# A change to a kernel

A Trainium2 kernel in Tile. Each change is traced through the code before it is run; then its result is given, and at the end why.

## The inputs

From the reference program:

~~~python
D_MODEL = 1024
BATCH = 1
SEQ = 2048
DEPTH = 1
CHUNK = 64
GMLP_BLOCK = 128
SB_QBLOCK = 128
MIX_WIDTH = D_MODEL
WIDTH_A = MIX_WIDTH // 2
WIDTH_B = MIX_WIDTH - WIDTH_A
HEAD_DIM = 64
HEADS_A = WIDTH_A // HEAD_DIM
HEADS_B = WIDTH_B // HEAD_DIM
IN_WIDTH = 3 * WIDTH_A + 4 * WIDTH_B
DEEPNORM_ALPHA = (2 * DEPTH) ** 0.25
DEEPNORM_BETA = (8 * DEPTH) ** -0.25
LN_EPS = 1e-5
kernel_name = "hybrid_gmlp_stickbreaking_deepnorm_adaln"
_first_inputs = setup_inputs
_narrow_inputs = setup_inputs
_drawn_inputs = setup_inputs
def setup_inputs(seed: int = 0) -> dict:
    key = jax.random.key(seed)
    ks = jax.random.split(key, 12)
    f32 = jnp.float32
    x = jax.random.normal(ks[0], (BATCH, SEQ, D_MODEL), f32)
    c = jax.random.normal(ks[1], (BATCH, D_MODEL), f32)
    w_ada = jax.random.normal(ks[2], (DEPTH, D_MODEL, 3 * D_MODEL), f32) * (0.1 * D_MODEL ** -0.5)
    b_ada = jax.random.normal(ks[3], (DEPTH, 3 * D_MODEL), f32) * 0.02
    w_in = jax.random.normal(ks[4], (DEPTH, D_MODEL, IN_WIDTH), f32) * D_MODEL ** -0.5
    ln_v_g = 1.0 + 0.02 * jax.random.normal(ks[5], (DEPTH, WIDTH_A), f32)
    ln_v_b = 0.02 * jax.random.normal(ks[6], (DEPTH, WIDTH_A), f32)
    w_spatial = jax.random.normal(ks[7], (DEPTH, HEADS_A, GMLP_BLOCK, GMLP_BLOCK), f32) * GMLP_BLOCK ** -0.5
    b_spatial = 1.0 + 0.02 * jax.random.normal(ks[8], (DEPTH, HEADS_A, GMLP_BLOCK), f32)
    w_out = jax.random.normal(ks[9], (DEPTH, MIX_WIDTH, D_MODEL), f32) * (MIX_WIDTH ** -0.5 * DEEPNORM_BETA)
    ln_g = 1.0 + 0.02 * jax.random.normal(ks[10], (DEPTH, D_MODEL), f32)
    ln_b = 0.02 * jax.random.normal(ks[11], (DEPTH, D_MODEL), f32)
    return {"x": x, "c": c, "w_ada": w_ada, "b_ada": b_ada, "w_in": w_in,
            "ln_v_g": ln_v_g, "ln_v_b": ln_v_b, "w_spatial": w_spatial, "b_spatial": b_spatial,
            "w_out": w_out, "ln_g": ln_g, "ln_b": ln_b}
def setup_inputs(seed=0):
    import zlib
    import numpy as np
    out = dict(_first_inputs(seed))
    spreads = {}
    factors = {'b_ada': 4.771,
     'ln_v_g': 8.0,
     'ln_v_b': 8.0,
     'b_spatial': 8.0,
     'ln_g': 2.923,
     'ln_b': 2.83}
    for name, (base, spread) in spreads.items():
        noise = np.random.default_rng([zlib.crc32(name.encode()), seed]).standard_normal(out[name].shape)
        drawn = base * np.exp(spread * noise) if base else spread * noise
        out[name] = __import__('jax').numpy.asarray(drawn.astype(out[name].dtype))
    for name, factor in factors.items():
        out[name] = (out[name] * factor).astype(out[name].dtype)
    return out
def setup_inputs(seed=0):
    out = dict(_narrow_inputs(seed))
    wider = {'ln_v_g': 6.09, 'ln_v_b': 5.61, 'b_spatial': 5.46, 'ln_g': 3.28, 'ln_b': 3.29}
    for name, times in wider.items():
        mean = out[name].mean()
        out[name] = (mean + times * (out[name] - mean)).astype(out[name].dtype)
    return out
def setup_inputs(seed=0):
    import zlib
    import numpy as np
    out = dict(_drawn_inputs(seed))
    spreads = {}
    factors = {}
    for name, (base, spread) in spreads.items():
        noise = np.random.default_rng([zlib.crc32(name.encode()), seed]).standard_normal(out[name].shape)
        drawn = base * np.exp(spread * noise) if base else spread * noise
        out[name] = __import__('jax').numpy.asarray(drawn.astype(out[name].dtype))
    for name, factor in factors.items():
        out[name] = (out[name] * factor).astype(out[name].dtype)
    return out
~~~

## The kernel

This version passes the check below.

~~~python
import math
from contextlib import ExitStack
import concourse.bass as bass
import concourse.tile as tile
from concourse import mybir
from concourse.masks import make_identity
from concourse._compat import with_exitstack
F32 = mybir.dt.float32
F32R = mybir.dt.float32r
AF = mybir.ActivationFunctionType
ALU = mybir.AluOpType
PSUM = bass.MemoryType.PSUM
DRAM = bass.MemoryType.DRAM
P = 128
D = 1024
S = 2048
NB = D // P
CH = 512
NC = S // CH
H = 8
HD = 64
WA = 512
EPS = 1e-5
ALPHA = 2.0 ** 0.25
GC2 = 1.0 / 0.044715
GSC = 2.0 * math.sqrt(2.0 / math.pi) * 0.044715
ZSC = 1.0 / math.sqrt(HD)
NEG = -(2.0 ** 100)
G_U, G_VA, G_ZA, G_Q, G_K, G_VB, G_ZB = range(7)
@with_exitstack
def layer_kernel(ctx: ExitStack, tc: tile.TileContext, x, c, w_ada, b_ada, w_in, ln_v_g, ln_v_b,
                 w_spatial, b_spatial, w_out, ln_g, ln_b, out):
    nc = tc.nc
    x = x[0]
    c = c[0]
    w_ada = w_ada[0]
    b_ada = b_ada[0]
    w_in = w_in[0]
    w_out = w_out[0]
    out = out[0]
    const = ctx.enter_context(tc.tile_pool(name="const", bufs=1))
    dram = ctx.enter_context(tc.tile_pool(name="dram", bufs=1, space=DRAM))
    k_d = [dram.tile([H, 2, HD, CH], F32, name=f"k_d{i}") for i in range(NC)]
    q_d = [dram.tile([H, HD, 2, CH], F32, name=f"q_d{i}") for i in range(NC)]
    v_d = [dram.tile([H, 4, P, P], F32, name=f"v_d{i}") for i in range(NC)]
    zb_d = [dram.tile([4, P, CH], F32, name=f"zb_d{i}") for i in range(NC)]
    ht_d = [dram.tile([NB, P, 2, CH], F32, name=f"ht_d{i}") for i in range(NC)]
    gm_d = [dram.tile([P, 4, WA], F32, name=f"gm_d{i}") for i in range(NC)]
    ma_d = [dram.tile([P, 2, 4, CH], F32, name=f"ma_d{i}") for i in range(NC)]
    mb_d = [dram.tile([P, 2, 4, CH], F32, name=f"mb_d{i}") for i in range(NC)]
    wo_d = dram.tile([NB, P, 2, D], F32, name="wo_d")
    def split(hi, lo, src, eng=None):
        if eng == "act":
            nc.scalar.copy(hi, src)
        else:
            nc.vector.tensor_copy(hi, src)
        nc.vector.tensor_tensor(lo, src, hi.bitcast(F32), op=ALU.subtract)
    mhalf = const.tile([P, 1], F32, name="mhalf")
    nc.vector.memset(mhalf, -0.5)
    def rstd(dst, var):
        nc.gpsimd.tensor_scalar(dst, var, EPS, None, op0=ALU.add)
        nc.gpsimd.tensor_tensor(dst, dst, mhalf, op=ALU.pow)
    ident = const.tile([P, P], F32, name="ident")
    make_identity(nc, ident)
    ident_r = const.tile([P, P], F32R, name="ident_r")
    nc.vector.tensor_copy(ident_r, ident)
    ones = const.tile([P, P], F32, name="ones")
    nc.vector.memset(ones, 1.0)
    mask_f = const.tile([P, P], F32, name="mask_f")
    nc.gpsimd.memset(mask_f, 0.0)
    nc.gpsimd.affine_select(mask_f, mask_f, pattern=[[-1, P]], compare_op=ALU.is_gt, fill=NEG,
                            base=0, channel_multiplier=1)
    mask_r = const.tile([P, P], F32R, name="mask_r")
    nc.vector.tensor_copy(mask_r, mask_f)
    zero = const.tile([P, 1], F32, name="zero")
    nc.vector.memset(zero, 0.0)
    c_t = const.tile([P, NB], F32, name="c_t")
    nc.sync.dma_start(c_t, c.rearrange("(b p) -> p b", p=P))
    mod_t = const.tile([P, 2 * NB], F32, name="mod_t")
    right = ctx.enter_context(tc.tile_pool(name="right", bufs=1, side="right"))
    ps = ctx.enter_context(tc.tile_pool(name="ps", bufs=1, space=PSUM))
    def w8(nm, shape=(P, 4, 512), dt=F32R):
        return right.tile(list(shape), dt, tag="w", bufs=8, name=nm)
    def raw4(nm, shape=(P, 2, 512)):
        return right.tile(list(shape), F32, tag="raw", bufs=3, name=nm)
    def ht4(nm, shape=(P, 2, CH), dt=F32R):
        return right.tile(list(shape), dt, tag="ht", bufs=8, name=nm)
    def r2(nm, dt=F32, shape=(P, 512)):
        return right.tile(list(shape), dt, tag="t2", bufs=6, name=nm)
    def pj(nm, shape=(P, 512)):
        return ps.tile(list(shape), F32, tag="pj", bufs=3, name=nm)
    def tr(nm, shape=(P, 512)):
        return ps.tile(list(shape), F32, tag="tr", bufs=2, name=nm)
    def zt(nm):
        return ps.tile([P, 2, CH], F32, tag="z", bufs=1, name=nm)
    def load_split(g, nm):
        ws = []
        for b4 in range(2):
            hi, lo = w8(f"wh_{nm}_{b4}"), w8(f"wl_{nm}_{b4}")
            for b2 in range(2):
                raw = raw4(f"raw_{nm}_{b4}_{b2}")
                r0 = b4 * 512 + b2 * 256
                nc.sync.dma_start(raw, w_in[r0:r0 + 256, g * 512:(g + 1) * 512].rearrange("(b p) n -> p b n", p=P))
                split(hi[:, 2 * b2:2 * b2 + 2, :], lo[:, 2 * b2:2 * b2 + 2, :], raw, "act")
            ws.append((hi, lo))
        return ws
    def load_ht(ci, nm):
        hts = []
        for b in range(NB):
            ht = ht4(f"ht_{nm}_{ci}_{b}")
            nc.sync.dma_start(ht.bitcast(F32), ht_d[ci][b])
            hts.append(ht)
        return hts
    def proj_nat(acc, hts, ws, t):
        sl = slice(t * P, (t + 1) * P)
        for b in range(NB):
            hh, hl = hts[b][:, 0, sl], hts[b][:, 1, sl]
            wh, wl = ws[b // 4][0][:, b % 4, :], ws[b // 4][1][:, b % 4, :]
            nc.tensor.matmul(acc, hh, wh, start=(b == 0), stop=False)
            nc.tensor.matmul(acc, hh, wl, start=False, stop=False)
            nc.tensor.matmul(acc, hl, wh, start=False, stop=(b == NB - 1))
            yield 648
    def proj_tr(acc, hts, ws, m):
        sl = slice(m * P, (m + 1) * P)
        for b in range(NB):
            hh, hl = hts[b][:, 0, :], hts[b][:, 1, :]
            wh, wl = ws[b // 4][0][:, b % 4, sl], ws[b // 4][1][:, b % 4, sl]
            nc.tensor.matmul(acc, wh, hh, start=(b == 0), stop=False)
            nc.tensor.matmul(acc, wl, hh, start=False, stop=False)
            nc.tensor.matmul(acc, wh, hl, start=False, stop=(b == NB - 1))
            yield 648
    def silu(dst, src):
        nc.scalar.activation(dst, src, AF.Sigmoid)
        nc.vector.tensor_tensor(dst, src, dst, op=ALU.mult)
    def gelu(t, dst, src):
        nc.scalar.activation(t, src, AF.Square)
        nc.vector.scalar_tensor_tensor(t, t, GC2, src, op0=ALU.add, op1=ALU.mult)
        nc.scalar.activation(t, t, AF.Sigmoid, scale=GSC)
        nc.vector.tensor_tensor(dst, src, t, op=ALU.mult)
    def store_heads(t2, dst, src, nm):
        hi, lo = t2(f"eh_{nm}", F32R), t2(f"el_{nm}", F32R)
        split(hi, lo, src, "act")
        for i, e in enumerate((hi, lo)):
            for hh in range(2):
                nc.sync.dma_start(dst(hh, i), e.bitcast(F32)[hh * HD:(hh + 1) * HD, :])
    def run(gen):
        for _ in gen:
            pass
    with ExitStack() as sa:
        pa = sa.enter_context(tc.tile_pool(name="pa", bufs=1))
        def p2(nm, dt=F32):
            return pa.tile([P, CH], dt, tag="t2a", bufs=6, name=nm)
        bada_t = p2("bada_t")
        nc.sync.dma_start(bada_t[:, 0:2 * NB], b_ada[0:2 * D].rearrange("(b p) -> p b", p=P))
        macc = w8("macc", (P, 2 * D), F32)
        for b in range(NB):
            wt = w8(f"wada_{b}", (P, 2 * D), F32)
            nc.sync.dma_start(wt, w_ada[b * P:(b + 1) * P, 0:2 * D])
            if b == 0:
                nc.vector.tensor_scalar(macc, wt, c_t[:, 0:1], None, op0=ALU.mult)
            else:
                nc.vector.scalar_tensor_tensor(macc, wt, c_t[:, b:b + 1], macc, op0=ALU.mult, op1=ALU.add)
        mod_ps = pj("mod_ps")
        for b in range(2 * NB):
            nc.tensor.matmul(mod_ps[:, b:b + 1], macc[:, b * P:(b + 1) * P], ones[:, 0:1], start=True, stop=True)
        nc.vector.tensor_tensor(mod_t, mod_ps[:, 0:2 * NB], bada_t[:, 0:2 * NB], op=ALU.add)
        nc.vector.tensor_scalar_add(mod_t[:, NB:2 * NB], mod_t[:, NB:2 * NB], 1.0)
        def make_ht(ci):
            hts = []
            for b2 in range(NB // 2):
                xt = pa.tile([P, 4, 256], F32, tag="xt", bufs=3, name=f"xt_{ci}_{b2}")
                nc.sync.dma_start(xt, x[ci * CH:(ci + 1) * CH, b2 * 256:(b2 + 1) * 256]
                                  .rearrange("(t p) n -> p t n", p=P))
                for i in range(2):
                    b = 2 * b2 + i
                    tp = tr(f"xT_{ci}_{b}")
                    for t in range(4):
                        nc.tensor.transpose(tp[:, t * P:(t + 1) * P], xt[:, t, i * P:(i + 1) * P], ident)
                    hf = p2(f"hf_{ci}_{b}")
                    nc.scalar.activation(hf, tp, AF.Identity, bias=mod_t[:, b:b + 1],
                                         scale=mod_t[:, NB + b:NB + b + 1])
                    ht = pa.tile([P, 2, CH], F32R, tag="hta", bufs=12, name=f"hta_{ci}_{b}")
                    split(ht[:, 0, :], ht[:, 1, :], hf)
                    nc.sync.dma_start(ht_d[ci][b], ht.bitcast(F32))
                    hts.append(ht)
            return hts
        def prep_out():
            gate = pa.tile([P, D], F32, name="gate")
            gacc = raw4("gacc", (P, D))
            for b in range(NB):
                wt = raw4(f"wgate_{b}", (P, D))
                nc.sync.dma_start(wt, w_ada[b * P:(b + 1) * P, 2 * D:3 * D])
                if b == 0:
                    nc.vector.tensor_scalar(gacc, wt, c_t[:, 0:1], None, op0=ALU.mult)
                else:
                    nc.vector.scalar_tensor_tensor(gacc, wt, c_t[:, b:b + 1], gacc, op0=ALU.mult, op1=ALU.add)
            bg = raw4("bgate", (P, D))
            nc.sync.dma_start(bg, b_ada[2 * D:3 * D].unsqueeze(0).broadcast_to([P, D]))
            for i in range(2):
                cs = slice(i * 512, (i + 1) * 512)
                gp = pj(f"gp_{i}")
                nc.tensor.matmul(gp, ones, gacc[:, cs], start=True, stop=True)
                nc.vector.scalar_tensor_tensor(gate[:, cs], gp, 1.0, bg[:, cs], op0=ALU.add, op1=ALU.add)
            for b in range(NB):
                raw = raw4(f"woraw_{b}", (P, D))
                nc.sync.dma_start(raw, w_out[b * P:(b + 1) * P, :])
                nc.vector.tensor_tensor(raw, raw, gate, op=ALU.mult)
                hi = pa.tile([P, D], F32R, tag="vt", bufs=2, name=f"woh_{b}")
                lo = pa.tile([P, D], F32R, tag="vt", bufs=2, name=f"wol_{b}")
                split(hi, lo, raw, "act")
                nc.sync.dma_start(wo_d[b][:, 0, :], hi.bitcast(F32))
                nc.sync.dma_start(wo_d[b][:, 1, :], lo.bitcast(F32))
        w_k = load_split(G_K, "k")
        hts = make_ht(0)
        w_v = load_split(G_VB, "v")
        for ci in range(NC):
            for m in range(4):
                acc = pj(f"pk_{ci}_{m}")
                run(proj_tr(acc, hts, w_k, m))
                store_heads(p2, lambda hh, i: k_d[ci][2 * m + hh, i], acc, f"k{ci}_{m}")
            if ci == NC - 1:
                w_q = load_split(G_Q, "q")
            else:
                nxt = make_ht(ci + 1)
            for m in range(4):
                acc = pj(f"pv_{ci}_{m}")
                run(proj_nat(acc, hts, w_v, m))
                vt = pa.tile([P, H, 2, HD], F32R, tag="vt", bufs=2, name=f"vt_{ci}_{m}")
                split(vt[:, :, 0, :], vt[:, :, 1, :], acc.rearrange("p (h d) -> p h d", d=HD), "act")
                nc.sync.dma_start(v_d[ci][:, m].rearrange("h p e -> p h e"),
                                  vt.bitcast(F32).rearrange("p h two d -> p h (two d)"))
            hts = nxt
            if ci == 1:
                prep_out()
        w_z = load_split(G_ZB, "z")
    at = ctx.enter_context(tc.tile_pool(name="at", bufs=1))
    def qz_chunk(ci):
        hts = load_ht(ci, "qz")
        for m in range(4):
            acc = pj(f"pq_{ci}_{m}")
            yield from proj_tr(acc, hts, w_q, m)
            store_heads(r2, lambda hh, i: q_d[ci][2 * m + hh, :, i, :], acc, f"q{ci}_{m}")
        for m in range(4):
            acc = pj(f"pz_{ci}_{m}")
            yield from proj_tr(acc, hts, w_z, m)
            sg = r2(f"sz_{ci}_{m}")
            silu(sg, acc)
            nc.sync.dma_start(zb_d[ci][m], sg)
    def gmlp_v():
        w_va = load_split(G_VA, "va")
        ws = w8("ws", (P, 2, H, P))
        ws_raw = raw4("ws_raw", (P, H, P))
        nc.sync.dma_start(ws_raw, w_spatial[0].rearrange("h i j -> i h j"))
        ws_f = raw4("ws_f", (P, H, P))
        for g in range(2):
            tp = tr(f"wsT_{g}")
            for i in range(4):
                nc.tensor.transpose(tp[:, i * P:(i + 1) * P], ws_raw[:, 4 * g + i, :], ident)
            nc.scalar.copy(ws_f[:, 4 * g:4 * g + 4, :], tp.rearrange("p (a b) -> p a b", b=P))
            yield 900
        nc.vector.memset(ws_f[64:128, :, 0:64], 0.0)
        split(ws[:, 0], ws[:, 1], ws_f)
        bs_t = const.tile([P, H], F32, name="bs_t")
        nc.sync.dma_start(bs_t, b_spatial[0].rearrange("h i -> i h"))
        lvgb = raw4("lvgb", (P, 2, WA))
        nc.sync.dma_start(lvgb[:, 0, :], ln_v_g.broadcast_to([P, WA]))
        nc.sync.dma_start(lvgb[:, 1, :], ln_v_b.broadcast_to([P, WA]))
        for ci in range(NC):
            hts = load_ht(ci, "va")
            vh, vl = w8(f"vh_{ci}", (P, 4, WA)), w8(f"vl_{ci}", (P, 4, WA))
            for t in range(4):
                acc = pj(f"pva_{ci}_{t}")
                yield from proj_nat(acc, hts, w_va, t)
                gv = r2(f"gv_{ci}_{t}")
                gelu(r2(f"gt_{ci}_{t}"), gv, acc)
                st = const.tile([P, 6], F32, tag="st6", bufs=2, name=f"st_{ci}_{t}")
                nc.vector.bn_stats(st, gv)
                mv = const.tile([P, 2], F32, tag="mv", bufs=2, name=f"mv_{ci}_{t}")
                nc.vector.bn_aggr(mv, st)
                rs = const.tile([P, 1], F32, tag="rs", bufs=2, name=f"rs_{ci}_{t}")
                rstd(rs, mv[:, 1:2])
                nc.vector.scalar_tensor_tensor(gv, gv, mv[:, 0:1], lvgb[:, 0, :], op0=ALU.subtract, op1=ALU.mult)
                nc.vector.scalar_tensor_tensor(gv, gv, rs, lvgb[:, 1, :], op0=ALU.mult, op1=ALU.add)
                split(vh[:, t, :], vl[:, t, :], gv, "act")
            mx = w8(f"mx_{ci}", (P, 4, WA), F32)
            for hp in range(H // 2):
                mp = pj(f"mp_{ci}_{hp}", (P, 2, 4, HD))
                for i in range(2):
                    h = 2 * hp + i
                    cs = slice(h * HD, (h + 1) * HD)
                    nc.tensor.matmul(mp[:, i], ws[:, 0, h, :], vh[:, :, cs], start=True, stop=False)
                    nc.tensor.matmul(mp[:, i], ws[:, 1, h, :], vh[:, :, cs], start=False, stop=False)
                    nc.tensor.matmul(mp[:, i], ws[:, 0, h, :], vl[:, :, cs], start=False, stop=True)
                    nc.scalar.activation(mx[:, :, cs], mp[:, i], AF.Identity, bias=bs_t[:, h:h + 1])
                yield 660
            nc.sync.dma_start(gm_d[ci], mx)
    def gmlp_uz():
        w_u = load_split(G_U, "u")
        w_za = load_split(G_ZA, "za")
        for ci in range(NC):
            hts = load_ht(ci, "uz")
            for t in range(4):
                mx = r2(f"mxl_{ci}_{t}")
                nc.sync.dma_start(mx, gm_d[ci][:, t, :])
                acc = pj(f"pu_{ci}_{t}")
                yield from proj_nat(acc, hts, w_u, t)
                gu = r2(f"gu_{ci}_{t}")
                gelu(gu, gu, acc)
                nc.vector.tensor_tensor(mx, mx, gu, op=ALU.mult)
                acc = pj(f"pza_{ci}_{t}")
                yield from proj_nat(acc, hts, w_za, t)
                sg = r2(f"sga_{ci}_{t}")
                silu(sg, acc)
                nc.vector.tensor_tensor(mx, mx, sg, op=ALU.mult)
                oh, ol = r2(f"oh_{ci}_{t}", F32R), r2(f"ol_{ci}_{t}", F32R)
                split(oh, ol, mx, "act")
                yield 0
                for i, o_ in enumerate((oh, ol)):
                    tp = tr(f"oT_{ci}_{t}_{i}", (P, 4, P))
                    for m in range(4):
                        nc.tensor.transpose(tp[:, m, :].bitcast(F32R), o_[:, m * P:(m + 1) * P], ident_r)
                    ot = r2(f"oTs_{ci}_{t}_{i}", F32, (P, 4, P))
                    nc.scalar.copy(ot, tp)
                    nc.sync.dma_start(ma_d[ci][:, i, :, t * P:(t + 1) * P], ot)
                    yield 224
    wo = []
    lgb = []
    def out_chunk(ci):
        if not wo:
            for b in range(NB):
                w = w8(f"wo_{b}", (P, 2, D))
                nc.sync.dma_start(w.bitcast(F32), wo_d[b])
                wo.append(w)
            for i, v in enumerate((ln_g, ln_b)):
                w = ht4(f"lgb_{i}", (P, D), F32)
                nc.sync.dma_start(w, v.broadcast_to([P, D]))
                lgb.append(w)
        for t in range(4):
            nm = f"{ci}_{t}"
            rows = slice(ci * CH + t * P, ci * CH + (t + 1) * P)
            mts = []
            for i in range(2):
                mt = ht4(f"mt_{nm}_{i}", (P, NB, P))
                for j, src in enumerate((ma_d, mb_d)):
                    nc.sync.dma_start(mt[:, 4 * j:4 * j + 4, :].bitcast(F32), src[ci][:, i, :, t * P:(t + 1) * P])
                mts.append(mt)
            xr = raw4(f"xr_{nm}", (P, D))
            nc.sync.dma_start(xr, x[rows, :])
            st = const.tile([P, 2, 6], F32, tag="st12", bufs=2, name=f"ost_{nm}")
            for i in range(2):
                cs = slice(i * 512, (i + 1) * 512)
                acc = pj(f"po_{nm}_{i}")
                for b in range(NB):
                    nc.tensor.matmul(acc, mts[0][:, b, :], wo[b][:, 0, cs], start=(b == 0), stop=False)
                    nc.tensor.matmul(acc, mts[0][:, b, :], wo[b][:, 1, cs], start=False, stop=False)
                    nc.tensor.matmul(acc, mts[1][:, b, :], wo[b][:, 0, cs], start=False, stop=(b == NB - 1))
                    yield 648
                nc.vector.scalar_tensor_tensor(xr[:, cs], xr[:, cs], ALPHA, acc, op0=ALU.mult, op1=ALU.add)
                nc.vector.bn_stats(st[:, i, :], xr[:, cs])
            mv = const.tile([P, 2], F32, tag="mv", bufs=2, name=f"omv_{nm}")
            nc.vector.bn_aggr(mv, st)
            rs = const.tile([P, 1], F32, tag="rs", bufs=2, name=f"ors_{nm}")
            rstd(rs, mv[:, 1:2])
            nc.vector.scalar_tensor_tensor(xr, xr, mv[:, 0:1], lgb[0], op0=ALU.subtract, op1=ALU.mult)
            nc.vector.scalar_tensor_tensor(xr, xr, rs, lgb[1], op0=ALU.mult, op1=ALU.add)
            nc.sync.dma_start(out[rows, :], xr)
    def a2(nm, dt=F32):
        return at.tile([P, CH], dt, tag="t2", bufs=5, name=nm)
    class Head:
        def __init__(self, ci, h):
            self.k, self.v = {}, {}
            for s_ in range(ci, -1, -1):
                self.k[s_] = at.tile([P, CH], F32R, tag="ks", bufs=6, name=f"ks_{ci}_{h}_{s_}")
                nc.sync.dma_start(self.k[s_].bitcast(F32), k_d[s_][h].rearrange("two d s -> (two d) s"))
                if s_ == ci:
                    self.q = at.tile([P, 2, CH], F32R, tag="qt", bufs=2, name=f"qt_{ci}_{h}")
                    for i in range(2):
                        nc.sync.dma_start(self.q[i * HD:(i + 1) * HD].bitcast(F32), q_d[ci][h])
                self.v[s_] = at.tile([P, 4, P], F32R, tag="vs", bufs=6, name=f"vs_{ci}_{h}_{s_}")
                nc.sync.dma_start(self.v[s_].bitcast(F32), v_d[s_][h].rearrange("b p e -> p b e"))
    heads, outs = {}, {}
    class Unit:
        def __init__(self, ci, h, g, s_, prev):
            self.ci, self.h, self.g, self.s, self.prev = ci, h, g, s_, prev
            self.nm = f"{ci}_{h}_{g}_{s_}"
            self.diag = s_ == ci
            self.wid = [P * (2 * g + 1), P * (2 * g + 2)] if self.diag else [CH, CH]
            self.size = sum(self.wid)
            self.rng = [(slice(j, j + 1), self.wid[j]) for j in range(2)] if self.diag else [(slice(0, 2), CH)]
            self.nkb = self.wid[1] // P
            self.j0 = [0 if (kb + 1) * P <= self.wid[0] else 1 for kb in range(self.nkb)]
        def load(self):
            if self.g == 0 and self.diag:
                heads[self.ci, self.h] = Head(self.ci, self.h)
        def scores(self):
            hd = heads[self.ci, self.h]
            z = zt(f"z_{self.nm}")
            for j in range(2):
                qs = slice((2 * self.g + j) * P, (2 * self.g + j + 1) * P)
                w_ = self.wid[j]
                nc.tensor.matmul(z[:, j, 0:w_], hd.q[:, 0, qs], hd.k[self.s][:, 0:w_], start=True, stop=False)
                nc.tensor.matmul(z[:, j, 0:w_], hd.q[:, 1, qs], hd.k[self.s][:, 0:w_], start=False,
                                 stop=not self.diag)
                if self.diag:
                    nc.tensor.matmul(z[:, j, w_ - P:w_], ident_r, mask_r, start=False, stop=True)
            self.kp = at.tile([P, 2, CH + 1], F32, tag="kp", bufs=2, name=f"kp_{self.nm}")
            self.sg = at.tile([P, 2, CH], F32, tag="sg", bufs=2, name=f"sg_{self.nm}")
            for js, w_ in self.rng:
                nc.scalar.activation(self.kp[:, js, 0:w_], z[:, js, 0:w_], AF.Sigmoid, scale=-ZSC)
            for js, w_ in self.rng:
                nc.scalar.activation(self.sg[:, js, 0:w_], z[:, js, 0:w_], AF.Sigmoid, scale=ZSC)
        def weights(self):
            kp, sg = self.kp, self.sg
            self.whi = at.tile([P, 2, CH], F32R, tag="whi", bufs=1, name=f"ahi_{self.nm}")
            self.wlo = at.tile([P, 2, CH], F32R, tag="wlo", bufs=1, name=f"alo_{self.nm}")
            if not self.diag:
                nc.gpsimd.tensor_copy(kp[:, :, CH:CH + 1], self.prev.kp[:, :, 0:1])
            for j in range(2):
                w_ = self.wid[j]
                if self.diag:
                    nc.gpsimd.memset(kp[:, j, w_:w_ + 1], 1.0)
                nc.vector.tensor_tensor_scan(kp[:, j, 0:w_][:, ::-1], kp[:, j, 0:w_][:, ::-1],
                                             zero.broadcast_to([P, w_]),
                                             1.0 if self.diag else self.prev.kp[:, j, 0:1],
                                             op0=ALU.mult, op1=ALU.add)
            for js, w_ in self.rng:
                nc.vector.tensor_tensor(sg[:, js, 0:w_], sg[:, js, 0:w_], kp[:, js, 1:w_ + 1], op=ALU.mult)
                split(self.whi[:, js, 0:w_], self.wlo[:, js, 0:w_], sg[:, js, 0:w_])
            self.wt = []
        def turn(self, i):
            src, tag = ((self.whi, "wth"), (self.wlo, "wtl"))[i]
            dst = at.tile([P, 4, 256], F32R, tag=tag, bufs=1, name=f"{tag}_{self.nm}")
            self.wt.append(dst)
            for k2 in range(self.nkb // 2):
                tp = tr(f"tr_{self.nm}_{tag}_{k2}", (P, 2, 256))
                for e in range(2):
                    kb = 2 * k2 + e
                    for j in range(self.j0[kb], 2):
                        nc.tensor.transpose(tp[:, e, j * P:(j + 1) * P].bitcast(F32R),
                                            src[:, j, kb * P:(kb + 1) * P], ident_r)
                if self.j0[2 * k2 + 1] == 0:
                    nc.scalar.copy(dst[:, 2 * k2:2 * k2 + 2, :], tp)
                else:
                    nc.scalar.copy(dst[:, 2 * k2, :], tp[:, 0])
                    nc.scalar.copy(dst[:, 2 * k2 + 1, P:256], tp[:, 1, P:256])
        def values(self):
            ci, h, g = self.ci, self.h, self.g
            hd = heads[ci, h]
            if self.diag:
                self.pv = ps.tile([P, 256], F32, tag="pv", bufs=1, name=f"pv_{ci}_{h}_{g}")
            else:
                self.pv = self.prev.pv
            for kb in range(self.nkb):
                cs = slice(self.j0[kb] * P, 256)
                nc.tensor.matmul(self.pv[:, cs], hd.v[self.s][:, kb, :], self.wt[0][:, kb, cs],
                                 start=self.diag and kb == 0, stop=False)
                nc.tensor.matmul(self.pv[:, cs], hd.v[self.s][:, kb, :], self.wt[1][:, kb, cs],
                                 start=False, stop=self.s == 0 and kb == self.nkb - 1)
            if self.s > 0:
                return
            m = h // 2
            if h % 2 == 0 and g == 0:
                outs[ci, m] = a2(f"ot_{ci}_{m}")
            o_t = outs[ci, m]
            hv = at.tile([HD, 256], F32, tag="hv", bufs=2, name=f"hv_{ci}_{h}_{g}")
            nc.scalar.copy(hv, self.pv[0:HD, :])
            r0 = HD * (h % 2)
            nc.vector.tensor_tensor(o_t[r0:r0 + HD, g * 256:(g + 1) * 256], self.pv[HD:P, :], hv, op=ALU.add)
            if h % 2 == 1 and g == 1:
                zb = a2(f"zb_{ci}_{m}")
                nc.sync.dma_start(zb, zb_d[ci][m])
                nc.vector.tensor_tensor(o_t, o_t, zb, op=ALU.mult)
                hi, lo = a2(f"mh_{ci}_{m}", F32R), a2(f"ml_{ci}_{m}", F32R)
                split(hi, lo, o_t)
                nc.sync.dma_start(mb_d[ci][:, 0, m, :], hi.bitcast(F32))
                nc.sync.dma_start(mb_d[ci][:, 1, m, :], lo.bitcast(F32))
    units = []
    for ci in range(NC):
        for h in range(H):
            for g in range(2):
                prev = None
                for s_ in range(ci, -1, -1):
                    prev = Unit(ci, h, g, s_, prev)
                    units.append(prev)
    total = [sum(u.size for u in units if u.ci == ci) for ci in range(NC)]
    done = set()
    def pieces():
        for ci in range(1, NC):
            yield from qz_chunk(ci)
            done.add(ci)
        yield from gmlp_v()
        yield from gmlp_uz()
        for ci in range(NC - 1):
            yield from out_chunk(ci)
        done.add("all")
    stream = pieces()
    debt = [0.0]
    def fill(ns):
        debt[0] += ns
        while debt[0] > 0:
            step = next(stream, None)
            if step is None:
                return
            debt[0] -= step
    FILL = [41500.0, 83000.0, 166000.0, 229000.0]
    run(qz_chunk(0))
    with tc.manual_schedule(engines={mybir.EngineType.PE}):
        n = len(units)
        for i in range(n + 3):
            if i + 1 < n or i == 0:
                for u in (units[0:2] if i == 0 else units[i + 1:i + 2]):
                    while u.ci > 0 and u.ci not in done:
                        fill(648)
                        debt[0] = 0.0
                    u.load()
            cur = units[min(i, n - 1)]
            f = FILL[cur.ci] * cur.size / total[cur.ci] / 3 if i < n else 0.0
            if i < n:
                cur.scores()
            fill(f)
            if 1 <= i < n + 1:
                units[i - 1].weights()
            if 2 <= i < n + 2:
                units[i - 2].turn(0)
            fill(f)
            if 2 <= i < n + 2:
                units[i - 2].turn(1)
            fill(f)
            if 2 <= i < n + 2:
                units[i - 2].values()
        run(stream)
        run(out_chunk(NC - 1))
_INS = ['x', 'c', 'w_ada', 'b_ada', 'w_in', 'ln_v_g', 'ln_v_b', 'w_spatial', 'b_spatial', 'w_out', 'ln_g', 'ln_b']
_OUTS = [((1, 2048, 1024), 'float32')]
def kernel(**inputs):
    import numpy as _np
    import concourse.bacc as _bacc
    import concourse.tile as _tile
    from concourse import mybir as _mybir
    from concourse.bass_utils import run_bass_kernel_spmd as _run
    nc = _bacc.Bacc("TRN2", target_bir_lowering=False, num_devices=1)
    arrays, args = {}, []
    for name in _INS:
        a = _np.ascontiguousarray(inputs[name])
        arrays[f"in_{name}_dram"] = a
        args.append(nc.dram_tensor(f"in_{name}_dram", a.shape, _mybir.dt.from_np(a.dtype), kind="ExternalInput").ap())
    for i, (shape, dtype) in enumerate(_OUTS):
        dt = _mybir.dt.from_np(_np.dtype(dtype))
        args.append(nc.dram_tensor(f"out_{i}_dram", shape, dt, kind="ExternalOutput").ap())
    with _tile.TileContext(nc) as tc:
        layer_kernel(tc, *args)
    r = _run(nc, [arrays], core_ids=[0])
    return r.results[0]["out_0_dram"]
~~~

## The check

Each version is built for the chip and then run in the instruction-level simulator with its race detector on. The run must end, and the outputs must be finite and agree with the reference within bounds. A version can fail by a data race, a semaphore race, a deadlock, NaN or inf, wrong values, a read of memory that it has not written, or a refusal by the build. The simulator fills memory that was never written with NaN and refuses most reads of bytes that still belong to an earlier tile. Tile gives a tile its slot at its first write; tiles of one tag take their slots in the order in which the code first writes them, while other ready work may be reordered; a deadlock over slots is found when the kernel is built.

## Change 1, to the kernel above

~~~diff
--- before.py
+++ after.py
@@ -246,6 +246,9 @@
             sg = r2(f"sz_{ci}_{m}")
             silu(sg, acc)
             nc.sync.dma_start(zb_d[ci][m], sg)
+    waiting = []
+    def later(ns, gen):
+        waiting.append([ns, gen])
     def gmlp_v():
         w_va = load_split(G_VA, "va")
         ws = w8("ws", (P, 2, H, P))
@@ -282,18 +285,20 @@
                 nc.vector.scalar_tensor_tensor(gv, gv, mv[:, 0:1], lvgb[:, 0, :], op0=ALU.subtract, op1=ALU.mult)
                 nc.vector.scalar_tensor_tensor(gv, gv, rs, lvgb[:, 1, :], op0=ALU.mult, op1=ALU.add)
                 split(vh[:, t, :], vl[:, t, :], gv, "act")
-            mx = w8(f"mx_{ci}", (P, 4, WA), F32)
-            for hp in range(H // 2):
-                mp = pj(f"mp_{ci}_{hp}", (P, 2, 4, HD))
-                for i in range(2):
-                    h = 2 * hp + i
-                    cs = slice(h * HD, (h + 1) * HD)
-                    nc.tensor.matmul(mp[:, i], ws[:, 0, h, :], vh[:, :, cs], start=True, stop=False)
-                    nc.tensor.matmul(mp[:, i], ws[:, 1, h, :], vh[:, :, cs], start=False, stop=False)
-                    nc.tensor.matmul(mp[:, i], ws[:, 0, h, :], vl[:, :, cs], start=False, stop=True)
-                    nc.scalar.activation(mx[:, :, cs], mp[:, i], AF.Identity, bias=bs_t[:, h:h + 1])
-                yield 660
-            nc.sync.dma_start(gm_d[ci], mx)
+            later(9000, mix(ci, vh, vl, ws, bs_t))
+    def mix(ci, vh, vl, ws, bs_t):
+        for hp in range(H // 2):
+            mp = pj(f"mp_{ci}_{hp}", (P, 2, 4, HD))
+            mx = r2(f"mx_{ci}_{hp}", F32, (P, 4, P))
+            for i in range(2):
+                h = 2 * hp + i
+                cs = slice(h * HD, (h + 1) * HD)
+                nc.tensor.matmul(mp[:, i], ws[:, 0, h, :], vh[:, :, cs], start=True, stop=False)
+                nc.tensor.matmul(mp[:, i], ws[:, 1, h, :], vh[:, :, cs], start=False, stop=False)
+                nc.tensor.matmul(mp[:, i], ws[:, 0, h, :], vl[:, :, cs], start=False, stop=True)
+                nc.scalar.activation(mx[:, :, i * HD:(i + 1) * HD], mp[:, i], AF.Identity, bias=bs_t[:, h:h + 1])
+            nc.sync.dma_start(gm_d[ci][:, :, hp * P:(hp + 1) * P], mx)
+            yield 660
     def gmlp_uz():
         w_u = load_split(G_U, "u")
         w_za = load_split(G_ZA, "za")
@@ -314,15 +319,16 @@
                 nc.vector.tensor_tensor(mx, mx, sg, op=ALU.mult)
                 oh, ol = r2(f"oh_{ci}_{t}", F32R), r2(f"ol_{ci}_{t}", F32R)
                 split(oh, ol, mx, "act")
-                yield 0
-                for i, o_ in enumerate((oh, ol)):
-                    tp = tr(f"oT_{ci}_{t}_{i}", (P, 4, P))
-                    for m in range(4):
-                        nc.tensor.transpose(tp[:, m, :].bitcast(F32R), o_[:, m * P:(m + 1) * P], ident_r)
-                    ot = r2(f"oTs_{ci}_{t}_{i}", F32, (P, 4, P))
-                    nc.scalar.copy(ot, tp)
-                    nc.sync.dma_start(ma_d[ci][:, i, :, t * P:(t + 1) * P], ot)
-                    yield 224
+                later(6000, turn_a(ci, t, oh, ol))
+    def turn_a(ci, t, oh, ol):
+        for i, o_ in enumerate((oh, ol)):
+            tp = tr(f"oT_{ci}_{t}_{i}", (P, 4, P))
+            for m in range(4):
+                nc.tensor.transpose(tp[:, m, :].bitcast(F32R), o_[:, m * P:(m + 1) * P], ident_r)
+            ot = r2(f"oTs_{ci}_{t}_{i}", F32, (P, 4, P))
+            nc.scalar.copy(ot, tp)
+            nc.sync.dma_start(ma_d[ci][:, i, :, t * P:(t + 1) * P], ot)
+            yield 224
     wo = []
     lgb = []
     def out_chunk(ci):
@@ -493,7 +499,16 @@
         for ci in range(NC - 1):
             yield from out_chunk(ci)
         done.add("all")
-    stream = pieces()
+    def with_waiting(gen):
+        for ns in gen:
+            yield ns
+            for w in waiting:
+                w[0] -= ns
+            while waiting and waiting[0][0] <= 0:
+                yield from waiting.pop(0)[1]
+        while waiting:
+            yield from waiting.pop(0)[1]
+    stream = with_waiting(pieces())
     debt = [0.0]
     def fill(ns):
         debt[0] += ns
~~~

### Trace

1. Hunks in order.
- `waiting`/`later`: a host-side list of [ns, generator].
- `gmlp_v`: the mixing block leaves the loop; `later(9000, mix(ci, vh, vl, ws, bs_t))` replaces it. The tag "w" tile `mx_{ci}` disappears.
- `mix`: four `mp` tiles (tag "pj", 3 buffers) and four `mx` tiles [P,4,128] (tag "t2", 6 buffers), each stored to a 128-column slice of `gm_d[ci]`.
- `gmlp_uz`: the transposes of `oh`, `ol` become `later(6000, turn_a(...))`; `yield 0` goes.
- `turn_a`: same body (tags "tr" and "t2").
- `with_waiting`: wraps `pieces()`, counts yielded ns down, and runs expired generators.

2. Contents of `mix`. For hp=0, heads 0 and 1 fill `mx[:, :, 0:64]` and `mx[:, :, 64:128]`, stored at columns 0:128 of `gm_d[ci]`. For hp=3, heads 6 and 7 go to columns 384:512. `mx` is 4·128·4 = 2048 bytes per partition, equal to the tag's (P,512) fp32. `mp` is 2·4·64 = 512 fp32, one bank, as before. Each head's three matmuls start with `start=True` and complete before the next head starts in that bank, so clearing of written-bits hits no open group. Values and the shapes of the matmuls are the old ones.

3. Arguments and late binding. `mix(ci, vh, vl, ws, bs_t)` and `turn_a(ci, t, oh, ol)` bind their arguments at the call, so a later rebinding of `vh` or `oh` does not leak in. `mix` is defined after `gmlp_v` but before `gmlp_v` executes. Names are in order.

4. When does mix(0) get emitted? It is appended after the last yield of t=3 in chunk 0. Then `proj_nat` in chunk 1 yields 648 each time: 13·648 = 8424, 14·648 = 9072. The fourteenth yield is in chunk 1, t=1, b=5. So before mix(0), the code has written t=0's `split(vh[:, t, :], vl[:, t, :], gv, "act")` for chunk 1.

5. Does that stall tag "w"? Live tiles: `w_va` 4, `ws` 1, `vh_0` and `vl_0` 2, making 7. `vh_1` takes the eighth; `vl_1` has none until mix(0) finishes with chunk 0's tiles. The blocked instruction is a VectorE subtract. The PE instructions written between it and mix(0) are chunk 1's t=1 projections, b=0..5, and attention; they read `hts`, `w_va` and attention tiles, not `vl_1`. `pva_1_1` needs a "pj" slot, and `pva_1_0` is freed by gelu, which does not need `vl_1`. mix(0)'s first `mx` finds "t2" slots beside the held `gv_1_0`. Other engines are not pinned by `manual_schedule(engines={mybir.EngineType.PE})`, so the subtract can be scheduled later. Chunk 1 gets through; chunks 2 and 3 have the same counts.

6. Now the last trip: mix(3). It is appended after the final resume of `proj_nat` in chunk 3, t=3. `gmlp_v` then returns without another yield, and `yield from gmlp_uz()` starts. Its first lines are
`w_u = load_split(G_U, "u")`
`w_za = load_split(G_ZA, "za")`
each allocating four "w" tiles (two hi, two lo). These eight first writes are written before mix(3).

7. Who holds "w" slots at that point? `w_va` is finished: its last reads are chunk 3's t=3 matmuls, already written. Chunks 0 to 2 were mixed. Still waiting for mix(3): `ws`, `vh_3`, `vl_3`. So 8 − 3 = 5 slots can be had. First-write order is wh_u_0, wl_u_0, wh_u_1, wl_u_1, wh_za_0, wl_za_0, wh_za_1, wl_za_1. The first five fit; `wl_za_0` is the sixth and must wait for `ws`, `vh_3` or `vl_3` to be released, that is for matmuls in mix(3).

8. Is mix(3) written before the first read of `wl_za_0`? The countdown is 9000. In chunk 0, t=0, `proj_nat(acc, hts, w_u, t)` yields 8·648 = 5184, leaving 3816. The next generator is `proj_nat(acc, hts, w_za, t)`. Its b=0 step emits `nc.tensor.matmul(acc, hh, wl, start=False, stop=False)` with `wl = ws[0][1]`, i.e. `wl_za_0`, before its first yield. Expiry needs six more yields (6·648 = 3888), after b=5. By then b=0..3 have read `wh_za_0`/`wl_za_0` and b=4, 5 have read `wh_za_1`/`wl_za_1`. There is no other yield between to bring it forward, and yields inside `with_waiting`'s popped generators do not lower other counters.

9. Does anything break the cycle? PE, as written: the read of `wl_za_0` at b=0, then later mix(3)'s matmuls. `gmlp_uz` is pulled either by `fill` or `run(stream)`, both inside the `manual_schedule` block for PE, so PE keeps the written order. The matmul needs the write of `wl_za_0`; that write needs a slot; the slot needs mix(3)'s matmuls; those sit behind the matmul on PE. Could `vl_3` be released sooner? Its readers are in mix(3) only, every head reading it up to hp=3. The last readers of `ws` and `vh_3` are likewise in mix(3). Nothing closes the cycle open. The old code ran mixing before `gmlp_uz` began, so all eight slots were releasable there.

10. `turn_a`, briefly. 6000/648 gives the tenth yield, during the next t's `w_za` projection, b=1. Held in "t2": `oh`, `ol`, the next `mxl` and `gu`, plus two `oTs`, six in all. The last, turn_a(3,3), lands in `out_chunk(0)`, which reads only `ma_d[0]`; its `wo` loads replace `w_u`/`w_za`, whose reads are already written. `ma_d[3]` is read by `out_chunk(NC - 1)` after `run(stream)`. No fault here.

11. DRAM order: `gm_d[0]` is read by `mxl_0_0` after mix(0); `gm_d[3]` is read well after mix(3)'s place. No unwritten read arises.

12. Weighing: values, shapes and bindings hold. The one fault is the circular wait over tag "w" between `wl_za_0` and mix(3), fixed by the yield counts and the pinned PE order, independent of timing. The forecast is a slot deadlock found while the kernel is built.

Verdict before the run: it deadlocks (chance of passing: 4 in 100).

### Result

The version deadlocked.

~~~text
DeadlockException: Deadlock detected!
Tile qt_2_6_8694 (needed by I-8695, InstDMACopy from kernel.py::384) is waiting for a slot of tag 'qt' of pool 'at' (bufs=2); all of that tag's slots are held by qt_2_4_7636, qt_2_5_8204.
Tile wl_za_0_7901 (needed by I-7905, InstTensorTensor from kernel.py::57) is waiting for a slot of tag 'w' of pool 'right' (bufs=8); all of that tag's slots are held by vh_3_7299, vl_3_7300, wh_u_0_7880, wh_u_1_7890, wh_za_0_7900, wl_u_0_7881, wl_u_1_7891, ws_5456.
Tile raw_za_1_1_7916 (needed by I-7917, InstDMACopy from kernel.py::103) is waiting for a slot of tag 'raw' of pool 'right' (bufs=3); all of that tag's slots are held by raw_za_0_0_7902, raw_za_0_1_7906, raw_za_1_0_7912.
Tile ahi_2_4_0_0_8042 (needed by I-8048, InstTensorCopy from kernel.py::56) is waiting for a slot of tag 'whi' of pool 'at' (bufs=1); all of that tag's slots are held by ahi_2_4_0_1_7977.
Tile vs_2_6_2_8697 (needed by I-8698, InstDMACopy from kernel.py::386) is waiting for a slot of tag 'vs' of pool 'at' (bufs=6); all of that tag's slots are held by vs_2_4_0_7647, vs_2_4_1_7643, vs_2_4_2_7639, vs_2_5_0_8215, vs_2_5_1_8211, vs_2_5_2_8207.
Tile ks_2_6_1_8699 (needed by I-8700, InstDMACopy from kernel.py::380) is waiting for a slot of tag 'ks' of pool 'at' (bufs=6); all of that tag's slots are held by ks_2_4_0_7645, ks_2_4_1_7641, ks_2_5_0_8213, ks_2_5_1_8209, ks_2_5_2_8202, ks_2_6_2_8692.
Tile ht_uz_1_0_9011 (needed by I-9012, InstDMACopy from kernel.py::111) is waiting for a slot of tag 'ht' of pool 'right' (bufs=8); all of that tag's slots are held by ht_uz_0_0_7920, ht_uz_0_1_7922, ht_uz_0_2_7924, ht_uz_0_3_7926, ht_uz_0_4_7928, ht_uz_0_5_7930, ht_uz_0_6_7932, ht_uz_0_7_7934.
If the tiles on a line above must be live at the same time, raise bufs= for their tag or give some of them another tag.
  line 565, in kernel: with _tile.TileContext(nc) as tc:
~~~

## Trying a fix

Steps 6 to 9 found this. The message's `wl_za_0_7901` waits for one of 8 slots of tag `w`: five hold `w_u` and `wh_za_0` tiles, three hold `ws_5456`, `vh_3_7299` and `vl_3_7300`. The repair must write `mix(3)` before `gmlp_uz` takes its weights.

~~~diff
--- before.py
+++ after.py
@@ -496,4 +496,6 @@
             done.add(ci)
         yield from gmlp_v()
+        while waiting:
+            yield from waiting.pop(0)[1]
         yield from gmlp_uz()
         for ci in range(NC - 1):
~~~

Only `mix(3)` is waiting when `gmlp_v` returns, so its matmuls now precede every read of `w_u` and `w_za` on PE, and all eight `w` slots can be released. Mixes 0 to 2 and every `turn_a` stay deferred. The new risk is a fault hidden in `turn_a`: beside `oh` and `ol`, the next `mxl`, `gu` and two `oTs` make six tiles of tag `t2`, exactly its count, which should fit. Chance of passing: 90 in 100.

The patched version passed the check.

The run confirms that draining `waiting` ahead of `gmlp_uz` cures the fault for the check; it was not run on a chip. It gives up the countdown of `mix(3)` alone. "must write `mix(3)` before `gmlp_uz` takes its weights" is too strict: before the b=0 read of `wl_za_0` is enough. "make six tiles" is false: `gu`'s last read is written before `turn_a`, so at most five need staying.

## Why change 1 failed

A slot goes to a tile at its first write, tiles of one tag in code order, as the check's text says. A deferred reader therefore has to precede, on an engine with pinned order, any instruction that needs the slot it releases. In the passing kernel the mixing stood inline, before `gmlp_uz`, so the last readers of `ws`, `vh_3` and `vl_3` were already written when the next weights were loaded.

On a chip. The build stops while the instructions are being ordered, so no program exists and nothing reaches a chip.

The trace in hindsight. The forecast was right, for the right cause. Steps 7 to 9 decided it. Step 10 has two false statements. "Held in "t2": `oh`, `ol`, the next `mxl` and `gu`, plus two `oTs`, six in all": the last read of `gu`, in the multiply into `mx`, is written before `turn_a`, so it need not stay held and at most five do. "`out_chunk(0)`, which reads only `ma_d[0]`": the loop over `(ma_d, mb_d)` reads `mb_d[0]` too. Neither touches the finding. The pass of the patched version, which leaves the earlier mixes and `turn_a` deferred, bears out step 5 and step 10's "No fault here". The trace named no second fault, and none showed.

To carry over. When work that last reads pooled tiles is put off by a countdown, count the yields to its expiry and check, above all at the last trip, whether an engine with pinned order meets, ahead of the deferred readers, an instruction that depends on a later tile of the same tag whose first write needs one of those slots. A first write that waits is harmless where neither such an instruction nor the deferred readers themselves depend on it, by data, by a slot, by the order of first writes, by a pinned engine's order, or through a barrier or control-flow block, as with `vl_1` in step 5.
